# A change to a kernel

A Trainium2 kernel in raw Bass. Each change is traced through the code before it is run; then its result is given, and at the end why.

## The inputs

From the reference program:

~~~python
D_MODEL = 2048
BATCH = 1
SEQ = 256
DEPTH = 1
HEAD_DIM = 128
MIX_WIDTH = D_MODEL
A_HEADS = MIX_WIDTH // (2 * HEAD_DIM)
B_HEADS = MIX_WIDTH // (2 * HEAD_DIM)
A_WIDTH = A_HEADS * HEAD_DIM
B_WIDTH = B_HEADS * HEAD_DIM
DIFF_DIM = HEAD_DIM // 2
IN_WIDTH = 3 * A_WIDTH + 3 * B_WIDTH
DILATED_CONFIGS = ((128, 1), (512, 4), (2048, 16))
ROPE_THETA = 500000.0
ROPE_FRACTION = 4
D_FF = ((-(-8 * D_MODEL // 3) + 255) // 256) * 256
Q_BLOCK = 128
RMS_EPS = 1e-6
SUBLN_EPS = 1e-5
NEG_INF = -1e30
FOX_HEADS = 8
FOX_HD = 128
FOX_WIDTH = FOX_HEADS * FOX_HD
MLSTM_HEADS = 4
MLSTM_DQK = 128
MLSTM_DV = 256
MLSTM_QK_WIDTH = MLSTM_HEADS * MLSTM_DQK
MLSTM_V_WIDTH = MLSTM_HEADS * MLSTM_DV
MLSTM_CHUNK = 64
D_FF_2 = 5632
CONV_W = 3
EPS = 1e-6
OFF_FQ = 0
OFF_FK = OFF_FQ + FOX_WIDTH
OFF_FV = OFF_FK + FOX_WIDTH
OFF_FF = OFF_FV + FOX_WIDTH
OFF_MQ = OFF_FF + FOX_HEADS
OFF_MK = OFF_MQ + MLSTM_QK_WIDTH
OFF_MV = OFF_MK + MLSTM_QK_WIDTH
OFF_MO = OFF_MV + MLSTM_V_WIDTH
def setup_inputs(seed=0):
    out = dict(first_inputs(seed))
    for name, value in second_inputs(seed + 1).items():
        if name != "x":
            out[name + "_2"] = value
    return out
def setup_inputs(seed=0):
    import zlib
    import numpy as np
    out = dict(_drawn_inputs(seed))
    spreads = {}
    factors = {'lambda_qk': 8.0,
     'subln': 3.917,
     'norm_ffn': 3.302,
     'q_norm_g_2': 4.08,
     'k_norm_g_2': 3.201,
     'm_i_bias_2': 64.0,
     'conv_b_2': 4.135}
    for name, (base, spread) in spreads.items():
        noise = np.random.default_rng([zlib.crc32(name.encode()), seed]).standard_normal(out[name].shape)
        drawn = base * np.exp(spread * noise) if base else spread * noise
        out[name] = __import__('jax').numpy.asarray(drawn.astype(out[name].dtype))
    for name, factor in factors.items():
        out[name] = (out[name] * factor).astype(out[name].dtype)
    return out
~~~

## The kernel

This version passes the check below. Parts that the changes do not touch are left out, as marked.

~~~python
from contextlib import ExitStack
import math
import concourse.bass as bass
from concourse import mybir
F32 = mybir.dt.float32
F32R = mybir.dt.float32r
ALU = mybir.AluOpType
ACT = mybir.ActivationFunctionType
X = mybir.AxisListType.X
P = 128
D = 2048
S = 256
NT = S // P
KT = D // P
HEADS = 8
M_HEADS = 4
M_DV = 256
HALF = HEADS * P
# ... lines 19 to 24 left out
UK = 2
W = 512
NS = 4
WH = 384
C3 = 3 * HALF
THIRDS = (2048, 2048, FF - 4096)
OFF_GATES_F = C3
OFF_M = OFF_GATES_F + HEADS
OFF_GATES_IF = OFF_M + C3
OFF_GA = OFF_GATES_IF + 2 * M_HEADS
OFF_GM = OFF_GA + D
NG = HEADS + 2 * M_HEADS
# ... lines 37 to 39 left out
CONV_T = 2 * FF // P
# ... lines 41 to 74 left out
START_BANKS = (4, 5, 6, 7, 2, 3, 4, 5)
# ... lines 76 to 109 left out
        self.y_hi = one("y_hi")
        self.y_lo = one("y_lo")
def two_blocks(nc, a, out):
    ctx = ExitStack()
    with ctx:
        def sb(name, shape, dt=F32):
            return ctx.enter_context(nc.sbuf_tensor(name, [P, *shape], dt))
        def sem(name):
            return ctx.enter_context(nc.semaphore(name))
        x = sb("x", [NT, D])
        xT_hi, xT_lo = sb("xT_hi", [KT * S], F32R), sb("xT_lo", [KT * S], F32R)
        yT_hi, yT_lo = sb("yT_hi", [KT * S], F32R), sb("yT_lo", [KT * S], F32R)
        raw = [sb(f"raw{j}", [UK, W]) for j in range(NS)]
        w_hi = [sb(f"w_hi{j}", [UK, W], F32R) for j in range(NS)]
        w_lo = [sb(f"w_lo{j}", [UK, W], F32R) for j in range(NS)]
        z1, z2 = sb("z1", [NT, C3]), sb("z2", [NT, C3])
        ident, tri, ones = sb("ident", [P]), sb("tri", [P]), sb("ones", [P])
        causal = sb("causal", [3 * P])
        ln_count = sb("ln_count", [NT * S])
        rope_a = sb("rope_a", [2, NT * 2, 32])
        rope_b = sb("rope_b", [2, NT * 4, 16])
        gain = sb("gain", [N_GAIN])
        gain_qk = sb("gain_qk", [2])
        conv = sb("conv", [4 * CONV_T])
        gate_w = sb("gate_w", [KT, NG])
        gate_w_hi, gate_w_lo = sb("gate_w_hi", [KT, NG], F32R), sb("gate_w_lo", [KT, NG], F32R)
        gate_bias = sb("gate_bias", [NG])
        lam_t, minus_lam = sb("lam_t", [8]), sb("minus_lam", [1])
        minus_half = sb("minus_half", [NG])
        stage = sb("stage", [NT, 2, P])
        rot_u, rot_v = sb("rot_u", [P]), sb("rot_v", [P])
        qkT = sb("qkT", [2, S])
        prob = sb("prob", [NT * 2 * S])
        mix = sb("mix", [NT * S])
        pT = sb("pT", [2 * S])
        y = sb("y", [NT, S])
        junk = sb("junk", [W])
        neg_max, top = sb("neg_max", [NT, 2]), sb("top", [NT])
        den, rden = sb("den", [2, NT]), sb("rden", [2, NT])
        coef, floor = sb("coef", [NT]), sb("floor", [NT])
        head_ss, head_ms, head_rstd = sb("head_ss", [4]), sb("head_ms", [4]), sb("head_rstd", [4])
        eps_diff, eps_mlstm, eps_fox = (sb(n, [4]) for n in ("eps_diff", "eps_mlstm", "eps_fox"))
# ... lines 152 to 155 left out
        r_bc = prob[:, 0:S]
# ... lines 157 to 160 left out
        h_norm = prob[:, 2 * S:4 * S].rearrange("p (t n) -> p t n", t=NT)
        ps = [ctx.enter_context(nc.psum_tensor(f"ps{j}", [P, W], F32)) for j in range(8)]
        pair = (ps[0:2], ps[2:4])
        z1f, z2f = (z[:, :, :].rearrange("p t n -> p (t n)") for z in (z1, z2))
# ... lines 165 to 170 left out
        up_z = tiles4(z2f[:, 0:4 * S], S)
        tanh_z = tiles4(z2f[:, 4 * S:8 * S], S)
        tok_gate = z1f[:, 8 * (S + PAD):8 * (S + PAD) + NT * W].rearrange("p (t n) -> p t n", t=NT)
        tok_act = z2f[:, 0:NT * W].rearrange("p (t n) -> p t n", t=NT)
        tok_tanh = z2f[:, NT * W:2 * NT * W].rearrange("p (t n) -> p t n", t=NT)
        gain_final_bc = z2f[:, 8 * S:8 * S + D]
        fresh = [z2f[:, 2 * D + g * NT * W:2 * D + (g + 1) * NT * W].rearrange("p (t n) -> p t n", t=NT) for g in range(2)]
        merged = z1f[:, 0:NT * D].rearrange("p (t n) -> p t n", t=NT)
        gm_buf = z1f[:, NT * D:NT * (D + W)].rearrange("p (t n) -> p t n", t=NT)
        ga_buf = [[z2[:, 0, 0:W], z2[:, 1, 0:W]], [z2[:, 0, HALF:HALF + W], z2[:, 0, 2 * HALF:2 * HALF + W]],
                  [z1f[:, NT * (D + W):][:, t * W:(t + 1) * W] for t in range(NT)], [gm_buf[:, t, :] for t in range(NT)]]
        conv_rows = z2f[0:CONV_T, 0:4 * P].rearrange("p (j c) -> p j c", j=4)
# ... lines 183 to 185 left out
        sq_out0, sq_out1 = (v[:, D:3 * D].rearrange("p (t n) -> p t n", t=NT) for v in (z2f, z1f))
# ... lines 187 to 211 left out
        x2_ready, warm = sem("x2_ready"), sem("warm")
        stored = sem("stored")
        hb = HeadSems(sem, "diff", ("masked", "raw_max"))
        ha = HeadSems(sem, "dil", ("raw_max", "coef", "mixed", "sq", "ms", "rstd"))
        hm = HeadSems(sem, "mlstm", ("rope",))
        hf = HeadSems(sem, "fox", ("rope", "row_max", "coef", "mixed"))
        block = ctx.enter_context(nc.Block())
        ds = bass.ds
        def rows(w, k0=0, k1=None):
            r = w[k0:w.shape[0] if k1 is None else k1].rearrange("(u k p) n -> u p k n", k=UK, p=P)
            return [r[j] for j in range(r.shape[0])]
        def nothing(u):
# ... lines 224 to 232 left out
        def _(sp):
            sp.dma_start(gain_rows[0:KT, 0, :], a["norm_attn"][0].rearrange("(k c) -> k c", c=P)).then_inc(rows_landed, 16)
            sp.dma_start(ident[:], a["c_ident"]).then_inc(ident_landed, 16)
# ... lines 236 to 240 left out
            def load(n, i, step, src, width):
                sp.wait_ge(lo_ready, at(i, n + 1, step))
                sp.dma_start(raw[n % NS][:, :, 0:width], src).then_inc(raw_landed[n % NS], 16)
            def heads_turn(name, i, c0, behind=None):
                cols = a["w_in"][0][:, c0:c0 + C3].rearrange("(u k p) (c n) -> u k p c n", k=UK, p=P, c=3)
                n = PH[name][0]
                for g in range(2):
                    for u in range(8):
                        src = [cols[u][k][:, :, ds(at(i, g * P, 2 * P), P)] for k in range(UK)]
                        sp.wait_ge(lo_ready, at(i, n + 1, 16))
                        for k in range(UK):
                            sp.dma_start(raw[n % NS][:, k, 0:WH].rearrange("p (c n) -> p c n", c=3), src[k])\
# ... lines 253 to 256 left out
            def stream(name, loops, parts):
                step = sum(len(units) for units, _, _ in parts)
                with sp.Fori(0, loops) as i:
                    n = PH[name][0]
                    for units, col, width in parts:
                        c = col(i)
                        for u in units:
                            src = u[:, :, ds(c, width)]
                            load(n, i, step, src, width)
# ... lines 266 to 272 left out
            small += [(gain_rows[late:late + 1, 1, :], a["subln"]), (gain_rows[late + 1:late + 2, 1, :], a["q_norm_g_2"]),
# ... lines 274 to 276 left out
                     (tri[:], a["c_tri"]), (causal[:], a["c_causal"]),
# ... lines 278 to 285 left out
            def load_small(u):
                if u in X_BEHIND:
                    load_x(X_BEHIND.index(u) + 1)
                for dst, src in small[4 * (u - NS):4 * (u - NS) + 4] if u >= NS else ():
                    sp.dma_start(dst, src).then_inc(small_landed, 16)
            heads_turn("in_b", 0, C3, load_small)
            with sp.Fori(1, 4) as i:
                heads_turn("in_b", i, C3)
            with sp.Fori(0, 4) as i:
                heads_turn("in_a", i, 0)
            for i in range(2):
                for j in range(8):
                    n = PH["out_b"][0] + j
                    src, c = rows(w_out, HALF, D)[j % 4], (2 * i + j // 4) * W
                    if n < N_SPLIT and i == 0:
                        sp.wait_ge(lo_ready, n + 1)
                        for k in range(UK):
                            sp.dma_start(raw[n % NS][:, k, :], src[:, k, c:c + W]).then_inc(raw_landed[n % NS], 16)
                    else:
                        load(n, i, 8, src[:, :, c:c + W], W)
# ... lines 306 to 328 left out
            for g in range(4):
                cols = slice(g * W, (g + 1) * W)
                sp.wait_ge(by_dve, FREE + PH["ffn2_down2"][BY_DVE] + 2 * g + 2)
                sp.dma_start(out_v[:, :, cols], x[:, :, cols]).then_inc(stored, 16)
            sp.wait_ge(stored, 16 * 4)
        @block.tensor
        def _(pe):
            def by_token(acc, src, kt, n, k, width, first, last):
                hi, lo = src
                for t in range(NT):
                    q = slice(kt * S + t * P, kt * S + (t + 1) * P)
                    o = acc[t][:, 0:width]
                    pe.matmul(o, hi[:, q], w_hi[n % NS][:, k, 0:width], start=first, stop=False)
                    pe.matmul(o, hi[:, q], w_lo[n % NS][:, k, 0:width], start=False, stop=False)
                    mm = pe.matmul(o, lo[:, q], w_hi[n % NS][:, k, 0:width], start=False, stop=last)
                return mm
            def by_feature(acc, src, kt, n, k, first, last):
                hi, lo = (v[:, kt * S:(kt + 1) * S] for v in src)
                for f in range(4):
# ... lines 348 to 351 left out
                    mm = pe.matmul(o, w_lo[n % NS][:, k, c], hi, start=False, stop=last and f % 2 == 1)
                return mm
            def group(name, i, step, g, units, src, kt0, free, width=W, feature=False, ready=None, behind=nothing, u0=None, also=None):
# ... lines 355 to 358 left out
                for u in range(units):
# ... lines 360 to 363 left out
                    for k in range(UK):
                        j = u * UK + k
                        if feature:
                            mm = by_feature(pair[g], src, kt0 + j, n, k, j == 0, j == units * UK - 1)
                        else:
                            mm = by_token(pair[g], src, kt0 + j, n, k, width, j == 0, j == units * UK - 1)
                    mm.then_inc(slot_used, 1)
                    behind(u0 + u)
            def tiles_ready(base):
                return lambda u: pe.wait_ge(kt_lo, base + UK * (u + 1))
            def turn_qk(s, h):
                pe.wait_ge(s.staged, h.upto())
                if s is hm:
                    pe.wait_ge(hm.y_lo, h.num(2, FREE))
                for c in range(2):
                    for t in range(NT):
                        mm = pe.transpose(ps[4][:, c * S + t * P:c * S + (t + 1) * P], stage[:, t, c, :], ident[:])
                mm.then_inc(s.qk_T, 1)
            def turn_p(s, src, blocks):
                for j, c in enumerate(blocks):
                    mm = pe.transpose(ps[4][:, j * P:(j + 1) * P], src[:, c:c + P], ident[:])
                mm.then_inc(s.p_T, 1)
            def values(s, h, z, col, width, blocks):
                pe.wait_ge(s.pT, h.upto())
                if s is not hm:
                    pe.wait_ge(s.y_lo, h.num(1, FREE))
                for t in range(NT):
                    keys = [kt for kt in range(2) if (t, kt) in blocks]
                    for kt in keys:
                        j = blocks[t, kt]
                        mm = pe.matmul(ps[7][:, t * width:(t + 1) * width], pT[:, j * P:(j + 1) * P],
                                       z[:, kt, ds(col, width)], start=kt == keys[0], stop=kt == keys[-1])
                mm.then_inc(s.pv, 1)
            def turn_y(s, h, bank, c0, tiles):
                pe.wait_ge(s.y, h.upto(2))
                for e in range(tiles):
                    for t in range(NT):
                        c = c0 + e * S + t * P
                        mm = pe.transpose(bank[:, c:c + P], y[:, t, e * P:(e + 1) * P], ident[:])
                mm.then_inc(s.y_T, 1)
            FULL = {(t, kt): 2 * kt + t for t in range(NT) for kt in range(2)}
            FULL_SRC = [t * S + kt * P for kt in range(2) for t in range(NT)]
            CAUSAL = {(0, 0): 0, (1, 0): 1, (1, 1): 2}
            CAUSAL_SRC = [0, P, 2 * P]
            def start_T(j):
                for c in range(2):
                    for t in range(NT):
                        kt = 2 * j + c
                        mm = pe.transpose(ps[START_BANKS[j]][:, c * S + t * P:c * S + (t + 1) * P], x[:, t, kt * P:(kt + 1) * P], ident[:])
                mm.then_inc(kt_T, 1)
            def start_more(j):
                pe.wait_ge(x_landed[j // 2], 16)
                if START_BANKS[j] in START_BANKS[:j]:
                    pe.wait_ge(kt_lo, 2 * START_BANKS.index(START_BANKS[j]) + 2)
                start_T(j)
            pe.wait_ge(rows_landed, 16)
            pe.wait_ge(ident_landed, 16)
            pe.transpose(ps[0][:, 0:KT], gain_rows[0:KT, 0, :], ident[0:KT, 0:KT]).then_inc(rows_T, 1)
# ... lines 422 to 425 left out
            def diff_head(u, h):
                u_qk, u_scores, u_p, u_values, u_y = HEAD_STEPS
                if u == u_qk:
                    turn_qk(hb, h)
                if u == u_scores:
                    pe.wait_ge(hb.qkT, h.upto(2))
                    for t in range(NT):
                        for c in range(2):
                            e = slice(c * 64, (c + 1) * 64)
                            mm = pe.matmul(ps[5 + c][:, t * S:(t + 1) * S], qkT[e, 0, t * P:(t + 1) * P], qkT[e, 1, :],
                                           start=True, stop=True)
                            if t == NT - 1:
                                mm.then_inc(hb.scores, 1)
                if u == u_p:
                    pe.wait_ge(hb.mixed, h.upto(2))
                    turn_p(hb, mix, FULL_SRC)
                if u == u_values:
                    values(hb, h, z1, h.num(WH, 2 * P), P, FULL)
                if u == u_y:
                    turn_y(hb, h, ps[7], S, 1)
            def dil_head(u, h, at_units=HEAD_STEPS):
                u_qk, u_scores, u_p, u_values, u_y = at_units
                if u == u_qk:
                    turn_qk(ha, h)
                if u == u_scores:
                    pe.wait_ge(ha.qkT, h.upto(2))
                    for t in range(NT):
                        mm = pe.matmul(ps[5][:, t * S:(t + 1) * S], qkT[:, 0, t * P:(t + 1) * P], qkT[:, 1, :],
                                       start=True, stop=True)
                    mm.then_inc(ha.scores, 1)
                if u == u_p:
                    pe.wait_ge(ha.exps, h.upto(2))
                    turn_p(ha, prob, FULL_SRC)
                if u == u_values:
                    values(ha, h, z2, h.num(WH, 2 * P), P, FULL)
                if u == u_y:
                    turn_y(ha, h, ps[7], S, 1)
            def heads_turn(name, i, behind, ready=None):
                for g in range(2):
                    group(name, i, 16, g, 8, xT, 0, evac_free(by_act, name, BY_ACT, i, g), WH, ready=ready, behind=behind)
            def small_T():
# ... lines 467 to 469 left out
                pe.transpose(ps[4][:, 0:n_late], gain_rows[0:n_late, 1, :], ident[0:n_late, 0:n_late]).then_inc(rows_T, 1)
                for j in range(4):
                    mm = pe.transpose(ps[5][:, j * CONV_T:(j + 1) * CONV_T], conv_rows[:, j, :], ident[0:CONV_T, 0:CONV_T])
                mm.then_inc(rows_T, 1)
# ... lines 474 to 504 left out
            pe.wait_ge(hb.y_lo, FREE + HEADS)
# ... lines 506 to 509 left out
            def turn_x(q, base, summed=None):
                sem_, c0 = summed or (by_dve, FREE + SUMMED[base])
                pe.wait_ge(sem_, c0 + 2 * q + 2)
                pe.wait_ge(kt_lo, base + 4 * q - 4)
                for b in range(2):
                    for c in range(2):
                        for t in range(NT):
                            kt = 2 * b + c
                            mm = pe.transpose(ps[4 + 2 * (q % 2) + b][:, c * S + t * P:c * S + (t + 1) * P],
                                              fresh[q % 2][:, t, kt * P:(kt + 1) * P], ident[:])
                    mm.then_inc(kt_T, 1)
            def residual(name, units, src, kt0, base, summed=None, last=None, ready=None, also=None, first=nothing):
                for i in range(2):
                    def behind(u):
                        if i == 0:
                            first(u)
                        if u == 1 and i == 0 and last:
# ... lines 527 to 531 left out
                    for g in range(2):
                        group(name, i, 2 * units, g, units, src, kt0, evac_free(by_dve, name, BY_DVE, i, g),
                              ready=ready, behind=behind, also=also if g else None)
            residual("out_a", 4, yT, 0, KT, ready=lambda u: pe.wait_ge(ha.y_lo, FREE + UK * (u + 1)))
            def turn_act(up, fg, i):
                pe.wait_ge(by_dve, at(i, FREE + PH[up][BY_DVE], 4))
                pe.wait_ge(tok_lo, at(i, FREE + 2 * fg, 2))
                for f in range(4):
                    for t in range(NT):
                        mm = pe.transpose(ps[4 + f // 2][:, f % 2 * S + t * P:f % 2 * S + (t + 1) * P],
                                          tok_act[:, t, f * P:(f + 1) * P], ident[:])
                mm.then_inc(tok_T, 1)
            def ffn1():
                fg0 = 0
                for t, width in enumerate(THIRDS):
                    up, down, n_fg, units = f"ffn1_up{t}", f"ffn1_down{t}", width // W, width // (UK * P)
                    def up_turn(i, behind):
                        for g in range(2):
# ... lines 550 to 582 left out
            def gates():
                pe.wait_ge(gate_lo, 1)
                o = ps[4][0:NG, 0:S]
                for kt in range(KT):
# ... lines 587 to 589 left out
                    mm = pe.matmul(o, gate_w_lo[:, kt, :], xT_hi[:, c], start=False, stop=kt == KT - 1)
                mm.then_inc(gates_done, 1)
            def gates_back():
                pe.wait_ge(gates_copied, 1)
                for t in range(NT):
                    mm = pe.transpose(ps[5][:, t * NG:(t + 1) * NG], gates_T[:, t * P:(t + 1) * P], ident[0:NG, 0:NG])
                mm.then_inc(gates_done, 1)
            def cumulate():
                pe.wait_ge(log_f, 1)
                pe.matmul(ps[5][:, 0:NG], tri[:], lf[:, 0, :], start=True, stop=True)
                pe.matmul(ps[5][:, NG:2 * NG], ones[:], lf[:, 0, :], start=True, stop=False)
                pe.matmul(ps[5][:, NG:2 * NG], tri[:], lf[:, 1, :], start=False, stop=True).then_inc(cum_done, 1)
# ... lines 602 to 611 left out
            with pe.Fori(0, 4) as i:
                h = Head(i, 0, 1)
                def behind(u):
                    u_qk, u_scores, u_p, u_values, u_y = MLSTM_STEPS
                    if u == u_qk:
                        turn_qk(hm, h)
                    if u == 2:
                        pe.wait_ge(diag_ready, h.upto(2))
                        for kt in range(2):
                            mm = pe.matmul(ps[5][:, kt * P:(kt + 1) * P], ones[:], diag[:, kt, :], start=True, stop=True)
                        mm.then_inc(decay_bc, 1)
                    if u == u_scores:
                        pe.wait_ge(hm.qkT, h.upto(2))
                        for t, c, n in CAUSAL_COLS:
                            mm = pe.matmul(ps[6][:, c:c + n], qkT[:, 0, t * P:(t + 1) * P], qkT[:, 1, 0:n], start=True, stop=True)
                        mm.then_inc(hm.scores, 1)
                    if u == u_p:
                        pe.wait_ge(hm.mixed, h.upto(2))
                        turn_p(hm, mix, CAUSAL_SRC)
                    if u == u_values:
                        values(hm, h, z1, h.num(M_DV, HALF), M_DV, CAUSAL)
                    if u == u_y:
                        turn_y(hm, h, ps[4], 0, 2)
                for g in range(2):
                    group("in_f", i, 16, g, 8, xT, 0, evac_free(by_act, "in_f", BY_ACT, i, g), WH, behind=behind)
            def fox_head(u, h, at_units):
                u_qk, u_scores, u_p, u_values, u_y = at_units
                if u == u_qk:
                    turn_qk(hf, h)
                if u == u_scores:
                    pe.wait_ge(hf.qkT, h.upto(2))
                    pe.wait_ge(diag_ready, h.upto(2, 2 * M_HEADS + 2))
                    for t, c, n in CAUSAL_COLS:
                        pe.matmul(ps[6][:, c:c + n], qkT[:, 0, t * P:(t + 1) * P], qkT[:, 1, 0:n], start=True, stop=False)
                        for kt in range(t + 1):
                            mm = pe.matmul(ps[6][:, c + kt * P:c + (kt + 1) * P], ones[:], diag[:, kt, :],
                                           start=False, stop=kt == t)
                    mm.then_inc(hf.scores, 1)
                if u == u_p:
                    pe.wait_ge(hf.exps, h.upto(2))
                    turn_p(hf, prob, CAUSAL_SRC)
                if u == u_values:
                    values(hf, h, z2, h.num(P, 2 * HALF), P, CAUSAL)
                if u == u_y:
                    turn_y(hf, h, ps[7], S, 1)
            pe.wait_ge(hm.y_lo, FREE + 2 * M_HEADS)
            with pe.Fori(0, 4) as i:
                def behind(u):
                    fox_head(u, Head(i, 0, 1), FOX_M_STEPS)
                group("gate_m", i, 12, 0, 8, xT, 0, (by_act, at(i, FREE + PH["gate_m"][BY_ACT] - 2, 2)), behind=behind,
                      also=(hf.y_lo, Head(i, 0, 1).num(1, FREE)))
# ... lines 663 to 673 left out
            residual("proj_a", 4, yT, 0, *merge, ready=lambda u: pe.wait_ge(hf.y_lo, FREE + UK * (u + 1)),
                     also=(by_act, FREE + PH["proj_a"][BY_ACT]))
            residual("out2", 8, xT, 0, 4 * KT, last=merge, ready=tiles_ready(3 * KT))
            def broadcast_rstd():
                pe.wait_ge(r_diag, 2)
                for t in range(NT):
                    mm = pe.matmul(ps[4][:, t * P:(t + 1) * P], ones[:], diag[:, t, :], start=True, stop=True)
                mm.then_inc(r_bc_T, 1)
# ... lines 682 to 706 left out
        def _(act):
# ... lines 708 to 713 left out
            def turn(name, i, units, behind=nothing, width=W, ahead=True):
                for u in range(units):
                    if ahead or u + NS < units:
                        split(PH[name][0] + NS + u, i, units, width if u + NS < units else W)
                    behind(u)
# ... lines 719 to 721 left out
            def start_tile(kt):
# ... lines 723 to 725 left out
                nc.scalar.activation(xT_hi[:, kt * S:(kt + 1) * S], ps[START_BANKS[kt // 2]][:, kt % 2 * S:(kt % 2 + 1) * S],
# ... lines 727 to 752 left out
            def y_hi(s, h, bank, c0, tile0, tiles, scale):
                act.wait_ge(s.y_T, h.upto())
                for e in range(tiles):
                    nc.scalar.activation(yT_hi[:, ds(h.num(tiles * S, (tile0 + e) * S), S)], bank[:, c0 + e * S:c0 + (e + 1) * S],
                                         ACT.Copy, scale=scale(e)).then_inc(s.y_hi, 1)
            def diff_head(u, h):
                u_qk, u_scores, u_p, u_values, u_y = HEAD_STEPS
                if u == u_qk:
                    qk_out(hb, h, B_SCALE)
                if u == u_scores:
                    for c in range(2):
                        act.wait_ge(hb.row_max, h.upto(2, c + 1))
                        for t in range(NT):
                            nc.scalar.activation(prob[:, (2 * t + c) * S:(2 * t + c + 1) * S], ps[5 + c][:, t * S:(t + 1) * S],
                                                 ACT.Exp, bias=neg_max[:, t, c:c + 1],
                                                 accum_out=den[:, c, t:t + 1]).then_inc(hb.exps, 1)
                if u == u_p:
                    p_out(hb, h, 2 * S)
                if u == u_values:
                    squares(hb, h, P, rden[:, 0])
                if u == u_y:
                    y_hi(hb, h, ps[7], S, HEADS, 1, lambda e: gain[:, G_SUBLN:G_SUBLN + 1])
            def dil_head(u, h, at_units=HEAD_STEPS):
                u_qk, u_scores, u_p, _, u_y = at_units
                if u == u_qk:
                    qk_out(ha, h, 1.0)
                if u == u_scores:
                    act.wait_ge(ha.row_max, h.upto())
                    for t in range(NT):
                        nc.scalar.activation(prob[:, t * S:(t + 1) * S], mix[:, t * S:(t + 1) * S], ACT.Exp,
                                             bias=neg_max[:, 0, t:t + 1], accum_out=den[:, 0, t:t + 1]).then_inc(ha.exps, 1)
                if u == u_p:
                    p_out(ha, h, 2 * S)
                if u == u_y:
                    y_hi(ha, h, ps[7], S, 0, 1, lambda e: 1.0)
# ... lines 788 to 791 left out
            def behind(u):
# ... lines 793 to 803 left out
                heads_out(u, "in_b", 0, z1)
            turn("in_b", 0, 16, behind, WH)
            with act.Fori(1, 4) as i:
                def behind(u):
# ... lines 808 to 810 left out
                    heads_out(u, "in_b", i, z1)
                turn("in_b", i, 16, behind, WH)
            act.wait_ge(gain_ready, 3)
            def behind(u):
# ... lines 815 to 817 left out
                heads_out(u, "in_a", 0, z2)
            turn("in_a", 0, 16, behind, WH)
            with act.Fori(1, 4) as i:
                def behind(u):
# ... lines 822 to 824 left out
                    heads_out(u, "in_a", i, z2)
                turn("in_a", i, 16, behind, WH)
# ... lines 827 to 829 left out
            turn("out_b", 0, 8, behind)
            turn("out_b", 1, 8)
            def row_squares(name, q, e):
                act.wait_ge(by_dve, FREE + PH[name][BY_DVE] + 2 * q + 2)
                for t in range(NT):
                    act.wait_ge(part_sq, FREE + 8 * e + 2 * q + t)
                    nc.scalar.activation(junk[:], fresh[q % 2][:, t, :], ACT.Square, accum_out=part_ss[:, t, q:q + 1]).then_inc(part_sq, 1)
# ... lines 837 to 843 left out
            def residual(name, units, base, dst, gain0, e=None, also=nothing):
                for i in range(2):
# ... lines 846 to 855 left out
                    turn(name, i, 2 * units, behind)
            residual("out_a", 4, KT, xT_hi, G_FFN, 0)
            def ffn1():
                fg0 = 0
                for t, width in enumerate(THIRDS):
# ... lines 861 to 875 left out
                    turn(up, 0, 16, behind)
                    with act.Fori(1, n_fg) as i:
# ... lines 878 to 882 left out
                        turn(up, i, 16, behind)
# ... lines 884 to 888 left out
                    else:
                        for i in range(2):
                            turn(down, i, 2 * units, first if i == 0 else nothing)
                    fg0 += n_fg
            ffn1()
            def m_out(u, i, scales, func):
                for g in range(2):
                    if u == (8 if g == 0 else 15):
                        evac("in_m", i, g, z1, at(i, g * W, 2 * W), W, scales, func)
# ... lines 898 to 910 left out
            turn("in_m", 0, 16, behind)
            turn("in_m", 1, 16, lambda u: m_out(u, 1, rstd2, ACT.Copy))
# ... lines 913 to 932 left out
            turn("in_m", 2, 16, behind)
            with act.Fori(0, 4) as i:
                h = Head(i, 0, 1)
                def behind(u):
                    u_qk, _, u_p, u_values, u_y = MLSTM_STEPS
                    if u == u_qk:
                        qk_out(hm, h, HEAD_SCALE)
                    if u == 4:
                        act.wait_ge(hm.row_max, h.upto())
                        for t, c, n in CAUSAL_COLS:
                            nc.scalar.activation(prob[:, c:c + n], mix[:, c:c + n], ACT.Exp, bias=neg_max[:, 0, t:t + 1]).then_inc(hm.exps, 1)
# ... lines 944 to 946 left out
                    if u == u_p:
                        p_out(hm, h, 3 * P)
                    if u == u_values:
                        squares(hm, h, M_DV, rden[:, 0])
                    if u == u_y:
                        y_hi(hm, h, ps[4], 0, HEADS, 2, lambda e: gain[:, ds(h.num(2, G_M + e), 1)])
                    for g in range(2):
                        if u == 8 * g + 7:
                            evac("in_f", i, g, z2, at(i, g * WH, 2 * WH), WH, rstd2)
                turn("in_f", i, 16, behind, WH)
            def fox_head(u, h, at_units):
                u_qk, u_scores, u_p, _, u_y = at_units
                if u == 0:
                    act.wait_ge(hf.ms, h.num(1, FREE))
                    for t in range(NT):
                        for c in range(2):
                            nc.scalar.activation(junk[:, (2 * t + c) * P:(2 * t + c + 1) * P], z2[:, t, ds(h.num(P, c * HALF), P)], ACT.Square,
                                                 accum_out=head_ss[:, 2 * t + c:2 * t + c + 1]).then_inc(hf.sq, 1)
                if u == u_qk:
                    qk_out(hf, h, gain_qk[:, 1:2])
                if u == u_scores:
                    act.wait_ge(hf.raw_max, h.upto(2))
                    for t, c, n in CAUSAL_COLS:
                        nc.scalar.activation(prob[:, c:c + n], mix[:, c:c + n], ACT.Exp, bias=neg_max[:, 0, t:t + 1],
                                             accum_out=den[:, 0, t:t + 1]).then_inc(hf.exps, 1)
                if u == u_p:
                    p_out(hf, h, 3 * P)
                if u == u_y:
                    y_hi(hf, h, ps[7], S, 0, 1, lambda e: 1.0)
            with act.Fori(0, 4) as i:
# ... lines 977 to 981 left out
                turn("gate_m", i, 12, behind)
            act.wait_ge(by_dve, FREE + PH["gate_a"][BY_DVE])
            for i in range(2):
# ... lines 985 to 989 left out
                turn("gate_a", i, 16, behind)
# ... lines 991 to 995 left out
            def ffn2():
                fg0 = 0
                for t, width in enumerate(THIRDS):
# ... lines 999 to 1022 left out
                    turn(up, 0, 16, behind)
                    with act.Fori(1, n_fg) as i:
# ... lines 1025 to 1028 left out
                        turn(up, i, 16, behind)
# ... lines 1030 to 1032 left out
                    for i in range(2):
                        turn(down, i, 2 * units, behind if i == 0 else nothing, ahead=t < 2 or i == 0)
# ... lines 1035 to 1037 left out
        def _(dve):
# ... lines 1039 to 1045 left out
            def turn(name, i, units, behind=nothing, width=W, ahead=True, before=nothing):
                for u in range(units):
                    before(u)
                    if ahead or u + NS < units:
                        split(PH[name][0] + NS + u, i, units, width if u + NS < units else W)
                    behind(u)
# ... lines 1052 to 1054 left out
            def start_tiles(u):
                for kt in (2 * u, 2 * u + 1):
                    dve.wait_ge(kt_hi, 2 * u + 2)
                    c = slice(kt * S, (kt + 1) * S)
                    v.scalar_tensor_tensor(xT_lo[:, c], ps[START_BANKS[kt // 2]][:, kt % 2 * S:(kt % 2 + 1) * S],
# ... lines 1060 to 1090 left out
            def y_lo(s, h, bank, c0, tile0, tiles, scale):
                dve.wait_ge(s.y_hi, h.upto(tiles))
                for e in range(tiles):
                    c = ds(h.num(tiles * S, (tile0 + e) * S), S)
                    v.scalar_tensor_tensor(yT_lo[:, c], bank[:, c0 + e * S:c0 + (e + 1) * S], scale(e), f32(yT_hi[:, c]),
                                           ALU.mult, ALU.subtract).then_inc(s.y_lo, 1)
            def diff_head(u, h):
                _, u_scores, _, _, u_y = HEAD_STEPS
                if u == u_scores:
                    for c in range(2):
                        dve.wait_ge(hb.scores, h.upto(2, c + 1))
                        v.tensor_reduce(neg_max[:, :, c], ps[5 + c][:, :].rearrange("p (t s) -> p t s", t=NT), X, ALU.max,
                                        negate=True).then_inc(hb.row_max, 1)
                    dve.wait_ge(hb.exps, h.upto(4))
                    v.reciprocal(rden[:], den[:]).then_inc(hb.rden, 1)
                    dve.wait_ge(hb.rden, h.upto())
                    v.scalar_tensor_tensor(coef[:], rden[:, 1, :], minus_lam[:], den[:, 0, :], ALU.mult, ALU.mult).then_inc(hb.coef, 1)
                    dve.wait_ge(hb.coef, h.upto(2, 1))
                    for t in range(NT):
                        c0, c1 = (prob[:, (2 * t + c) * S:(2 * t + c + 1) * S] for c in range(2))
                        v.scalar_tensor_tensor(mix[:, t * S:(t + 1) * S], c1, coef[:, t:t + 1], c0, ALU.mult, ALU.add).then_inc(hb.mixed, 1)
                if u == u_y - 2:
                    dve.wait_ge(hb.rstd, h.upto())
                    v.scalar_tensor_tensor(coef[:], rden[:, 0, :], P ** 0.5, head_rstd[:, 0:NT], ALU.mult, ALU.mult).then_inc(hb.coef, 1)
                    dve.wait_ge(hb.coef, h.upto(2))
                    y_out(hb, h, P, coef)
                if u == u_y:
                    y_lo(hb, h, ps[7], S, HEADS, 1, lambda e: gain[:, G_SUBLN:G_SUBLN + 1])
            def dil_head(u, h, at_units=HEAD_STEPS):
                _, u_scores, _, _, u_y = at_units
                if u == u_scores:
                    dve.wait_ge(ha.scores, h.upto())
                    v.scalar_tensor_tensor(mix[:], ps[5][:], HEAD_SCALE, ln_count[:], ALU.mult, ALU.add).then_inc(ha.masked, 1)
                    dve.wait_ge(ha.masked, h.upto())
                    v.tensor_reduce(neg_max[:, 0, :], mix[:].rearrange("p (t s) -> p t s", t=NT), X, ALU.max,
                                    negate=True).then_inc(ha.row_max, 1)
                if u == u_y - 2:
                    dve.wait_ge(ha.exps, h.upto(2))
                    v.reciprocal(rden[:, 0, :], den[:, 0, :]).then_inc(ha.rden, 1)
                    dve.wait_ge(ha.rden, h.upto())
                    dve.wait_ge(ha.pv, h.upto())
                    y_out(ha, h, P, rden[:, 0])
# ... lines 1133 to 1174 left out
            def add_fresh(name, q, units, e):
# ... lines 1176 to 1179 left out
                for t in range(NT):
                    v.tensor_tensor(fresh[g][:, t, :], x[:, t, q * W:(q + 1) * W], pair[g][t][:], ALU.add).then_inc(by_dve, 1)
# ... lines 1182 to 1300 left out
            with dve.Fori(0, 4) as i:
                h = Head(i, 0, 1)
                def decay_diag():
                    for t in range(NT):
                        v.tensor_scalar(diag[:, t, :], ident[:], a_gate[:, t, ds(h.num(), 1)], None, ALU.mult).then_inc(diag_ready, 1)
                def decay_max():
                    dve.wait_ge(decay_bc, h.upto())
                    for t, c, n in CAUSAL_COLS:
                        v.tensor_tensor(mix[:, c:c + n], ps[5][:, 0:n], causal[:, c:c + n], ALU.add).then_inc(hm.masked, 1)
                    for t, c, n in CAUSAL_COLS:
                        dve.wait_ge(hm.masked, h.upto(2, t + 1))
                        v.tensor_reduce(top[:, t:t + 1], mix[:, c:c + n], X, ALU.max).then_inc(hm.raw_max, 1)
                    dve.wait_ge(hm.raw_max, h.upto(2))
                    v.tensor_scalar(neg_max[:, 0, :], top[:], 0.0, -1.0, ALU.max, ALU.mult).then_inc(hm.row_max, 1)
                def weigh():
                    dve.wait_ge(hm.exps, h.upto(2))
                    dve.wait_ge(hm.scores, h.upto())
                    for t, c, n in CAUSAL_COLS:
                        v.tensor_tensor_reduce(out=mix[:, c:c + n], in0=ps[6][:, c:c + n], in1=prob[:, c:c + n], scale=1.0, scalar=0.0,
                                               op0=ALU.mult, op1=ALU.add, accum_out=den[:, 0, t:t + 1]).then_inc(hm.mixed, 1)
                    dve.wait_ge(hm.mixed, h.upto(2))
# ... lines 1322 to 1326 left out
                    v.reciprocal(rden[:, 0, :], den[:, 0, :]).then_inc(hm.rden, 1)
                def result():
                    dve.wait_ge(hm.rstd, h.upto())
                    v.scalar_tensor_tensor(coef[:], rden[:, 0, :], M_DV ** 0.5, head_rstd[:, 0:NT], ALU.mult, ALU.mult).then_inc(hm.coef, 1)
                    dve.wait_ge(hm.coef, h.upto())
                    for t in range(NT):
                        v.tensor_scalar(h_norm[:, t, :], ps[7][:, t * M_DV:(t + 1) * M_DV], coef[:, t:t + 1], None, ALU.mult).then_inc(norm_step, 1)
                    for t in range(NT):
                        dve.wait_ge(norm_step, h.upto(2, t + 1))
                        v.scalar_tensor_tensor(y[:, t, :], z1[:, t, ds(h.num(M_DV, D), M_DV)], 1.0, h_norm[:, t, :], ALU.add, ALU.mult).then_inc(hm.y, 1)
# ... lines 1337 to 1349 left out
            def fox_head(u, h, at_units):
                _, u_scores, _, u_values, u_y = at_units
                if u == 0:
                    for t in range(NT):
                        v.tensor_scalar(diag[:, t, :], ident[:], f_sum[:, t, ds(h.num(), 1)], -1.0, ALU.mult, ALU.mult).then_inc(diag_ready, 1)
                if u == u_scores:
                    dve.wait_ge(hf.scores, h.upto())
                    for t, c, n in CAUSAL_COLS:
                        v.scalar_tensor_tensor(mix[:, c:c + n], ps[6][:, c:c + n], f_sum[:, t, ds(h.num(), 1)], causal[:, c:c + n],
                                               ALU.add, ALU.add).then_inc(hf.masked, 1)
                    for t, c, n in CAUSAL_COLS:
                        dve.wait_ge(hf.masked, h.upto(2, t + 1))
                        v.tensor_reduce(neg_max[:, 0, t:t + 1], mix[:, c:c + n], X, ALU.max, negate=True).then_inc(hf.raw_max, 1)
                if u == u_values:
                    dve.wait_ge(hf.exps, h.upto(2))
                    v.reciprocal(rden[:, 0, :], den[:, 0, :]).then_inc(hf.rden, 1)
                    dve.wait_ge(hf.rden, h.upto())
                    dve.wait_ge(hf.pv, h.upto())
# ... lines 1368 to 1384 left out
            def merge_a(q):
# ... lines 1386 to 1388 left out
                for t in range(NT):
                    v.scalar_tensor_tensor(fresh[g][:, t, :], ga_buf[q][t], 1.0, pair[g][t][:], ALU.add, ALU.mult).then_inc(by_dve, 1)
                for t in range(NT):
                    dve.wait_ge(by_dve, FREE + PH["proj_a"][BY_DVE] + 2 * q + t + 1)
                    v.tensor_tensor(fresh[g][:, t, :], fresh[g][:, t, :], merged[:, t, q * W:(q + 1) * W], ALU.add).then_inc(fresh_ready, 1)
# ... lines 1394 to 1401 left out
            def ffn2():
                r_both = r_bc.unsqueeze(1).to_broadcast([P, 2, S])
                def rstd_diag():
                    dve.wait_ge(rstd_ready, 5)
                    for t in range(NT):
                        v.tensor_scalar(diag[:, t, :], ident[:], rstd[:, t:t + 1], None, ALU.mult).then_inc(r_diag, 1)
# ... lines 1408 to 1485 left out
        def _(pool):
            g_ = nc.gpsimd
            g_.memset(ones[:], 1.0).then_inc(const_set, 1)
# ... lines 1489 to 1499 left out
            def factor(n, dst):
                g_.tensor_scalar(ms[:], ss[:], 1.0 / D, RMS_EPS, ALU.mult, ALU.add).then_inc(ms_ready, 1)
# ... lines 1502 to 1505 left out
            def rope_head(s, h, phase, z, table, heads4, rot):
# ... lines 1507 to 1509 left out
                g_.tensor_copy(stage[:].rearrange("p t c n -> p t (c n)"), z[:, :, ds(h.num(WH), 2 * P)]).then_inc(s.rope, 1)
# ... lines 1511 to 1529 left out
            pool.wait_ge(hb.qk_T, FREE + HEADS)
            with pool.Fori(0, 8) as i:
                rope_head(ha, Head(i, 0, 1), "in_a", z2, rope_a, 1, 32)
            def keep(name):
                with pool.Fori(0, 2) as i:
                    for g in range(2):
                        pool.wait_ge(by_dve, at(i, FREE + PH[name][BY_DVE] + 2 * g + 2, 4))
                        g_.tensor_copy(x[:, :, ds(i * (2 * W) + g * W, W)], fresh[g]).then_inc(x_kept, 1)
# ... lines 1538 to 1554 left out
            pool.wait_ge(ha.qk_T, FREE + HEADS)
            with pool.Fori(0, 4) as i:
                h = Head(i, 0, 1)
                pool.wait_ge(hm.qk_T, h.num(1, FREE))
                src = z1[:, :, 0:2 * M_HEADS * P].rearrange("p t (c n) -> p t c n", c=2)[:, :, :, ds(h.num(P), P)]
                g_.tensor_copy(stage[:], src).then_inc(hm.staged, 1)
                head_factor(hm, h, NT, 2, eps_mlstm)
            pool.wait_ge(hm.qk_T, FREE + M_HEADS)
            with pool.Fori(0, 8) as i:
                h = Head(i, 0, 1)
                head_factor(hf, h, 4, 4, eps_fox)
                pool.wait_ge(hf.rstd, h.upto())
                pool.wait_ge(hf.qk_T, h.num(1, FREE))
                z = z2[:, :, :].rearrange("p t (c n) -> p t c n", c=3)[:, :, 0:2, ds(h.num(P), P)]
                r = head_rstd[:].rearrange("p (t c) -> p t c", t=NT).unsqueeze(3).to_broadcast([P, NT, 2, P])
                g_.tensor_tensor(stage[:], z, r, ALU.mult).then_inc(hf.staged, 1)
# ... lines 1571 to 1576 left out
def _tables():
# ... lines 1578 to 1587 left out
    def rope(rot, copies):
# ... lines 1589 to 1591 left out
        both = [np.concatenate([c, c], 1), np.concatenate([-s, s], 1)]
# ... lines 1593 to 1615 left out
~~~

## The check

Each version is built for the chip and then run in the instruction-level simulator with its race detector on. The run must end, and the outputs must be finite and agree with the reference within bounds. A version can fail by a data race, a semaphore race, a deadlock, NaN or inf, wrong values, a read of memory that it has not written, or a refusal by the build. The simulator fills memory that was never written with NaN and refuses most reads of bytes that still belong to an earlier tile.

## Change 1, to the kernel above

~~~diff
--- before.py
+++ after.py
@@ -114,16 +114,23 @@
     with ctx:
         def sb(name, shape, dt=F32):
             return ctx.enter_context(nc.sbuf_tensor(name, [P, *shape], dt))
+        def rounded_view(name, shape, offset):
+            return nc.alloc_sbuf_tensor_at(name, [P, *shape], F32R, offset=offset)
+        def both(name, shape):
+            offset = -(-nc.sbuf_base // 32) * 32
+            return sb(name, shape), rounded_view(name + "_bits", shape, offset)
         def sem(name):
             return ctx.enter_context(nc.semaphore(name))
-        x = sb("x", [NT, D])
+        x, x_bits = both("x", [NT, D])
         xT_hi, xT_lo = sb("xT_hi", [KT * S], F32R), sb("xT_lo", [KT * S], F32R)
         yT_hi, yT_lo = sb("yT_hi", [KT * S], F32R), sb("yT_lo", [KT * S], F32R)
         raw = [sb(f"raw{j}", [UK, W]) for j in range(NS)]
         w_hi = [sb(f"w_hi{j}", [UK, W], F32R) for j in range(NS)]
         w_lo = [sb(f"w_lo{j}", [UK, W], F32R) for j in range(NS)]
-        z1, z2 = sb("z1", [NT, C3]), sb("z2", [NT, C3])
-        ident, tri, ones = sb("ident", [P]), sb("tri", [P]), sb("ones", [P])
+        z1 = sb("z1", [NT, C3])
+        z2, z2_bits = both("z2", [NT, C3])
+        ident, ident_bits = both("ident", [P])
+        tri, ones = sb("tri", [P]), sb("ones", [P])
         causal = sb("causal", [3 * P])
         ln_count = sb("ln_count", [NT * S])
         rope_a = sb("rope_a", [2, NT * 2, 32])
@@ -136,13 +143,13 @@
         gate_bias = sb("gate_bias", [NG])
         lam_t, minus_lam = sb("lam_t", [8]), sb("minus_lam", [1])
         minus_half = sb("minus_half", [NG])
-        stage = sb("stage", [NT, 2, P])
+        stage, stage_bits = both("stage", [NT, 2, P])
         rot_u, rot_v = sb("rot_u", [P]), sb("rot_v", [P])
         qkT = sb("qkT", [2, S])
-        prob = sb("prob", [NT * 2 * S])
-        mix = sb("mix", [NT * S])
+        prob, prob_bits = both("prob", [NT * 2 * S])
+        mix, mix_bits = both("mix", [NT * S])
         pT = sb("pT", [2 * S])
-        y = sb("y", [NT, S])
+        y, y_bits = both("y", [NT, S])
         junk = sb("junk", [W])
         neg_max, top = sb("neg_max", [NT, 2]), sb("top", [NT])
         den, rden = sb("den", [2, NT]), sb("rden", [2, NT])
@@ -174,6 +181,9 @@
         tok_act = z2f[:, 0:NT * W].rearrange("p (t n) -> p t n", t=NT)
         tok_tanh = z2f[:, NT * W:2 * NT * W].rearrange("p (t n) -> p t n", t=NT)
         gain_final_bc = z2f[:, 8 * S:8 * S + D]
+        z2_bits_f = z2_bits[:, :, :].rearrange("p t n -> p (t n)")
+        tok_act_bits = z2_bits_f[:, 0:NT * W].rearrange("p (t n) -> p t n", t=NT)
+        fresh_bits = [z2_bits_f[:, 2 * D + g * NT * W:2 * D + (g + 1) * NT * W].rearrange("p (t n) -> p t n", t=NT) for g in range(2)]
         fresh = [z2f[:, 2 * D + g * NT * W:2 * D + (g + 1) * NT * W].rearrange("p (t n) -> p t n", t=NT) for g in range(2)]
         merged = z1f[:, 0:NT * D].rearrange("p (t n) -> p t n", t=NT)
         gm_buf = z1f[:, NT * D:NT * (D + W)].rearrange("p (t n) -> p t n", t=NT)
@@ -333,6 +343,8 @@
             sp.wait_ge(stored, 16 * 4)
         @block.tensor
         def _(pe):
+            def turn(out, bits):
+                return pe.transpose(out.bitcast(F32R), bits, ident_bits[:])
             def by_token(acc, src, kt, n, k, width, first, last):
                 hi, lo = src
                 for t in range(NT):
@@ -377,11 +389,11 @@
                     pe.wait_ge(hm.y_lo, h.num(2, FREE))
                 for c in range(2):
                     for t in range(NT):
-                        mm = pe.transpose(ps[4][:, c * S + t * P:c * S + (t + 1) * P], stage[:, t, c, :], ident[:])
+                        mm = turn(ps[4][:, c * S + t * P:c * S + (t + 1) * P], stage_bits[:, t, c, :])
                 mm.then_inc(s.qk_T, 1)
             def turn_p(s, src, blocks):
                 for j, c in enumerate(blocks):
-                    mm = pe.transpose(ps[4][:, j * P:(j + 1) * P], src[:, c:c + P], ident[:])
+                    mm = turn(ps[4][:, j * P:(j + 1) * P], src[:, c:c + P])
                 mm.then_inc(s.p_T, 1)
             def values(s, h, z, col, width, blocks):
                 pe.wait_ge(s.pT, h.upto())
@@ -399,7 +411,7 @@
                 for e in range(tiles):
                     for t in range(NT):
                         c = c0 + e * S + t * P
-                        mm = pe.transpose(bank[:, c:c + P], y[:, t, e * P:(e + 1) * P], ident[:])
+                        mm = turn(bank[:, c:c + P], y_bits[:, t, e * P:(e + 1) * P])
                 mm.then_inc(s.y_T, 1)
             FULL = {(t, kt): 2 * kt + t for t in range(NT) for kt in range(2)}
             FULL_SRC = [t * S + kt * P for kt in range(2) for t in range(NT)]
@@ -409,7 +421,7 @@
                 for c in range(2):
                     for t in range(NT):
                         kt = 2 * j + c
-                        mm = pe.transpose(ps[START_BANKS[j]][:, c * S + t * P:c * S + (t + 1) * P], x[:, t, kt * P:(kt + 1) * P], ident[:])
+                        mm = turn(ps[START_BANKS[j]][:, c * S + t * P:c * S + (t + 1) * P], x_bits[:, t, kt * P:(kt + 1) * P])
                 mm.then_inc(kt_T, 1)
             def start_more(j):
                 pe.wait_ge(x_landed[j // 2], 16)
@@ -438,7 +450,7 @@
                                 mm.then_inc(hb.scores, 1)
                 if u == u_p:
                     pe.wait_ge(hb.mixed, h.upto(2))
-                    turn_p(hb, mix, FULL_SRC)
+                    turn_p(hb, mix_bits, FULL_SRC)
                 if u == u_values:
                     values(hb, h, z1, h.num(WH, 2 * P), P, FULL)
                 if u == u_y:
@@ -455,7 +467,7 @@
                     mm.then_inc(ha.scores, 1)
                 if u == u_p:
                     pe.wait_ge(ha.exps, h.upto(2))
-                    turn_p(ha, prob, FULL_SRC)
+                    turn_p(ha, prob_bits, FULL_SRC)
                 if u == u_values:
                     values(ha, h, z2, h.num(WH, 2 * P), P, FULL)
                 if u == u_y:
@@ -515,8 +527,8 @@
                     for c in range(2):
                         for t in range(NT):
                             kt = 2 * b + c
-                            mm = pe.transpose(ps[4 + 2 * (q % 2) + b][:, c * S + t * P:c * S + (t + 1) * P],
-                                              fresh[q % 2][:, t, kt * P:(kt + 1) * P], ident[:])
+                            mm = turn(ps[4 + 2 * (q % 2) + b][:, c * S + t * P:c * S + (t + 1) * P],
+                                              fresh_bits[q % 2][:, t, kt * P:(kt + 1) * P])
                     mm.then_inc(kt_T, 1)
             def residual(name, units, src, kt0, base, summed=None, last=None, ready=None, also=None, first=nothing):
                 for i in range(2):
@@ -538,8 +550,8 @@
                 pe.wait_ge(tok_lo, at(i, FREE + 2 * fg, 2))
                 for f in range(4):
                     for t in range(NT):
-                        mm = pe.transpose(ps[4 + f // 2][:, f % 2 * S + t * P:f % 2 * S + (t + 1) * P],
-                                          tok_act[:, t, f * P:(f + 1) * P], ident[:])
+                        mm = turn(ps[4 + f // 2][:, f % 2 * S + t * P:f % 2 * S + (t + 1) * P],
+                                          tok_act_bits[:, t, f * P:(f + 1) * P])
                 mm.then_inc(tok_T, 1)
             def ffn1():
                 fg0 = 0
@@ -627,7 +639,7 @@
                         mm.then_inc(hm.scores, 1)
                     if u == u_p:
                         pe.wait_ge(hm.mixed, h.upto(2))
-                        turn_p(hm, mix, CAUSAL_SRC)
+                        turn_p(hm, mix_bits, CAUSAL_SRC)
                     if u == u_values:
                         values(hm, h, z1, h.num(M_DV, HALF), M_DV, CAUSAL)
                     if u == u_y:
@@ -649,7 +661,7 @@
                     mm.then_inc(hf.scores, 1)
                 if u == u_p:
                     pe.wait_ge(hf.exps, h.upto(2))
-                    turn_p(hf, prob, CAUSAL_SRC)
+                    turn_p(hf, prob_bits, CAUSAL_SRC)
                 if u == u_values:
                     values(hf, h, z2, h.num(P, 2 * HALF), P, CAUSAL)
                 if u == u_y:
~~~

### Trace

1. The diff, in order.
 - New helpers: `rounded_view` places an F32R tensor at a given offset. `both` computes `-(-nc.sbuf_base // 32) * 32`, then allocates the F32 tensor and the F32R view.
 - `x`, `z2`, `ident`, `stage`, `prob`, `mix` and `y` get `_bits` twins; the statements holding `z1, z2` and `ident, tri, ones` are split.
 - `z2_bits_f`, `tok_act_bits` and `fresh_bits` are views of `z2_bits`.
 - A tensor-queue helper `turn(out, bits)` transposes with `out.bitcast(F32R)` and `ident_bits`.
 - `turn_qk` (bank 4), `turn_p` (bank 4), `turn_y` (bank 7 or 4), `start_T` (banks 4 to 7, 2, 3), `turn_x` (banks 4 to 7) and `turn_act` (banks 4, 5) call it.
 - The four callers of `turn_p` pass `mix_bits` or `prob_bits`. No semaphore, wait or loop changes.

2. Does each twin lie on its tensor? In `both`, `offset` is evaluated before `return sb(name, shape), rounded_view(...)`, and the tuple is evaluated left to right. So the offset is the aligned base before the F32 allocation. For `x` the shape is `[P, 2, 2048]`, 16384 bytes per partition, and the view has the same shape at 4 bytes per element. The match requires that the context allocator starts a tensor at the next 32-byte multiple. Before `stage` come tensors such as `minus_lam` of 4 bytes and `minus_half` of NG = 8 + 8 = 16 floats, 64 bytes. The allocator's rounding is not printed; a 32-byte rule makes the two agree everywhere, and the explicit rounding in the helper corresponds to such a rule. This is a residual risk, not a fault shown.

3. Could a view consume space or be overwritten by the next tensor? `alloc_sbuf_tensor_at` takes its offset, and `sb` calls afterwards continue from the allocator's base. If the base stays where `sb` left it, the next tensor starts after the F32 tensor, hence after the twin too. The F32 tensors keep their sizes and their relative order: z1, z2, ident, tri, ones. No F32 tensor is added, so the layout does not grow.

4. View arithmetic. `z2_bits` has NT * C3 = 2 * 3072 = 6144 elements. `fresh_bits[0]` is 4096 to 5120 and `fresh_bits[1]` is 5120 to 6144, ending exactly at the tensor's end. `fresh` uses the same expressions on `z2f`. `tok_act_bits` is 0 to 1024, as `tok_act`. In `turn_x`, q = 0 and 2 read group 0, q = 1 and 3 group 1, with kt = 0..3 covering 512 columns. In `turn_act`, f = 0..3 covers the same width. All indices agree with the F32 names.

5. Who writes the bytes before each first read?
 - `ident_bits`: the load `sp.dma_start(ident[:], a["c_ident"]).then_inc(ident_landed, 16)`, met by `pe.wait_ge(ident_landed, 16)` ahead of the first transpose on this queue.
 - `x_bits`: the `x` loads; `start_more` waits on `x_landed[j // 2]` before `start_T(j)`.
 - `stage_bits`: GpSimd writes `stage` and increments `s.staged`; `turn_qk` begins with `pe.wait_ge(s.staged, h.upto())`.
 - `mix_bits`: `hb.mixed` or `hm.mixed` at `h.upto(2)`; both rows or tiles increment it. `prob_bits`: `ha.exps` or `hf.exps` at `h.upto(2)`.
 - `y_bits`: `pe.wait_ge(s.y, h.upto(2))`.
 - `fresh_bits`: `sem_, c0` at `c0 + 2 * q + 2`; for q = 0 that is both tiles, for q = 3 all eight.
 - `tok_act_bits`: `by_dve` at `FREE + PH[up][BY_DVE]` plus 4 per trip.
 Every wait survives, and the bytes are ordered whichever name carries them. That ordering is by semaphore, so it does not depend on the builder knowing of the alias.

6. Reuse in the other direction: could a writer overtake a read through the new name? The transposes still increment `s.qk_T`, `s.p_T`, `s.y_T`, `kt_T`, `tok_T` on the last matmul of the group. The Trainium skill's tensor-engine page states that matmuls start and complete in program order, so the last one's increment covers the earlier ones. For `stage`, `rope_head` and the later loops wait on `qk_T`, for example `pool.wait_ge(hm.qk_T, h.num(1, FREE))`. Closed by the unchanged increments.

7. Operand legality. The helper gives output, data and identity all F32R, so no transpose mixes dtypes. The Trainium skill's PSUM page says a transpose writes the input dtype uncast; the F32R output matches. The bank bytes are still 4 per element: `turn_p` with four blocks fills 4 * 128 * 4 = 2048 bytes, one bank. Readers use the F32 handles `ps[j]`, so ScalarE and VectorE see float32. The remaining transposes, such as `pe.transpose(ps[0][:, 0:KT], gain_rows[0:KT, 0, :], ident[0:KT, 0:KT])`, keep F32 for both inputs; gates and conv rows likewise.

8. Would the builder object to F32R operands whose producers never rounded to F32R? The kernel's `xT_hi` and `w_hi` are separate F32R tensors written by engines, so a producer check is conceivable. Here the F32R twins are separate named tensors with no writer under that name, and all writes go to the F32 handles, so a check that goes by tensor has no unrounded producer to find. A check by address could refuse. The printed lines show no such check.

9. Values. Could the F32R pass lose low bits? The split in `start_tiles` subtracts `f32(xT_hi)` from the bank to form `xT_lo`, so truncation here would lose the low part. Transposition moves the element uncast according to the page cited, so the banks hold the full float32 words. Identity entries 0 and 1 are exact in any format.

10. Names: `turn` within `_(pe)` is local; ACT and DVE define their own `turn` in their functions. The printed tensor code calls no older `turn`. `both` in `_tables` belongs to another function.

11. Weighing. No ordering changed and every twin reads bytes that a kept wait covers. The riskiest new access is the read through `fresh_bits` and `stage_bits`, placed by computed offsets; it is closed by the identical index expressions, `pe.wait_ge(sem_, c0 + 2 * q + 2)` and `pe.wait_ge(s.staged, h.upto())`. The remaining doubts are a build refusal over F32R operands or the allocator's alignment, neither supported by a printed line. The forecast is that the version passes.

Verdict before the run: it passes the check (chance of passing: 80 in 100).

### Result

The version read memory that it had not written, or went out of bounds.

~~~text
RuntimeError: Attempt to read data for sbuf tensor ident_bits_51 (id: 28) accessed memory that's potentially conflicting with
  - ident (line 116, 
~~~

## Why change 1 failed

Another version passed the same check. Against the failing version (the hunks that bear on the fault; one other is left out):

~~~diff
--- before.py
+++ after.py
@@ -114,23 +114,16 @@
     with ctx:
         def sb(name, shape, dt=F32):
             return ctx.enter_context(nc.sbuf_tensor(name, [P, *shape], dt))
-        def rounded_view(name, shape, offset):
-            return nc.alloc_sbuf_tensor_at(name, [P, *shape], F32R, offset=offset)
-        def both(name, shape):
-            offset = -(-nc.sbuf_base // 32) * 32
-            return sb(name, shape), rounded_view(name + "_bits", shape, offset)
         def sem(name):
             return ctx.enter_context(nc.semaphore(name))
-        x, x_bits = both("x", [NT, D])
+        x = sb("x", [NT, D])
         xT_hi, xT_lo = sb("xT_hi", [KT * S], F32R), sb("xT_lo", [KT * S], F32R)
         yT_hi, yT_lo = sb("yT_hi", [KT * S], F32R), sb("yT_lo", [KT * S], F32R)
         raw = [sb(f"raw{j}", [UK, W]) for j in range(NS)]
         w_hi = [sb(f"w_hi{j}", [UK, W], F32R) for j in range(NS)]
         w_lo = [sb(f"w_lo{j}", [UK, W], F32R) for j in range(NS)]
-        z1 = sb("z1", [NT, C3])
-        z2, z2_bits = both("z2", [NT, C3])
-        ident, ident_bits = both("ident", [P])
-        tri, ones = sb("tri", [P]), sb("ones", [P])
+        z1, z2 = sb("z1", [NT, C3]), sb("z2", [NT, C3])
+        ident, tri, ones = sb("ident", [P]), sb("tri", [P]), sb("ones", [P])
         causal = sb("causal", [3 * P])
         ln_count = sb("ln_count", [NT * S])
         rope_a = sb("rope_a", [2, NT * 2, 32])
@@ -143,13 +136,13 @@
         gate_bias = sb("gate_bias", [NG])
         lam_t, minus_lam = sb("lam_t", [8]), sb("minus_lam", [1])
         minus_half = sb("minus_half", [NG])
-        stage, stage_bits = both("stage", [NT, 2, P])
+        stage = sb("stage", [NT, 2, P])
         rot_u, rot_v = sb("rot_u", [P]), sb("rot_v", [P])
         qkT = sb("qkT", [2, S])
-        prob, prob_bits = both("prob", [NT * 2 * S])
-        mix, mix_bits = both("mix", [NT * S])
+        prob = sb("prob", [NT * 2 * S])
+        mix = sb("mix", [NT * S])
         pT = sb("pT", [2 * S])
-        y, y_bits = both("y", [NT, S])
+        y = sb("y", [NT, S])
         junk = sb("junk", [W])
         neg_max, top = sb("neg_max", [NT, 2]), sb("top", [NT])
         den, rden = sb("den", [2, NT]), sb("rden", [2, NT])
@@ -181,9 +174,6 @@
         tok_act = z2f[:, 0:NT * W].rearrange("p (t n) -> p t n", t=NT)
         tok_tanh = z2f[:, NT * W:2 * NT * W].rearrange("p (t n) -> p t n", t=NT)
         gain_final_bc = z2f[:, 8 * S:8 * S + D]
-        z2_bits_f = z2_bits[:, :, :].rearrange("p t n -> p (t n)")
-        tok_act_bits = z2_bits_f[:, 0:NT * W].rearrange("p (t n) -> p t n", t=NT)
-        fresh_bits = [z2_bits_f[:, 2 * D + g * NT * W:2 * D + (g + 1) * NT * W].rearrange("p (t n) -> p t n", t=NT) for g in range(2)]
         fresh = [z2f[:, 2 * D + g * NT * W:2 * D + (g + 1) * NT * W].rearrange("p (t n) -> p t n", t=NT) for g in range(2)]
         merged = z1f[:, 0:NT * D].rearrange("p (t n) -> p t n", t=NT)
         gm_buf = z1f[:, NT * D:NT * (D + W)].rearrange("p (t n) -> p t n", t=NT)
@@ -343,8 +334,6 @@
             sp.wait_ge(stored, 16 * 4)
         @block.tensor
         def _(pe):
-            def turn(out, bits):
-                return pe.transpose(out.bitcast(F32R), bits, ident_bits[:])
             def by_token(acc, src, kt, n, k, width, first, last):
                 hi, lo = src
                 for t in range(NT):
@@ -389,11 +378,11 @@
                     pe.wait_ge(hm.y_lo, h.num(2, FREE))
                 for c in range(2):
                     for t in range(NT):
-                        mm = turn(ps[4][:, c * S + t * P:c * S + (t + 1) * P], stage_bits[:, t, c, :])
+                        mm = pe.transpose(ps[4][:, c * S + t * P:c * S + (t + 1) * P], stage[:, t, c, :], ident[:])
                 mm.then_inc(s.qk_T, 1)
             def turn_p(s, src, blocks):
                 for j, c in enumerate(blocks):
-                    mm = turn(ps[4][:, j * P:(j + 1) * P], src[:, c:c + P])
+                    mm = pe.transpose(ps[4][:, j * P:(j + 1) * P], src[:, c:c + P], ident[:])
                 mm.then_inc(s.p_T, 1)
             def values(s, h, z, col, width, blocks):
                 pe.wait_ge(s.pT, h.upto())
@@ -411,7 +400,7 @@
                 for e in range(tiles):
                     for t in range(NT):
                         c = c0 + e * S + t * P
-                        mm = turn(bank[:, c:c + P], y_bits[:, t, e * P:(e + 1) * P])
+                        mm = pe.transpose(bank[:, c:c + P], y[:, t, e * P:(e + 1) * P], ident[:])
                 mm.then_inc(s.y_T, 1)
             FULL = {(t, kt): 2 * kt + t for t in range(NT) for kt in range(2)}
             FULL_SRC = [t * S + kt * P for kt in range(2) for t in range(NT)]
@@ -421,7 +410,7 @@
                 for c in range(2):
                     for t in range(NT):
                         kt = 2 * j + c
-                        mm = turn(ps[START_BANKS[j]][:, c * S + t * P:c * S + (t + 1) * P], x_bits[:, t, kt * P:(kt + 1) * P])
+                        mm = pe.transpose(ps[START_BANKS[j]][:, c * S + t * P:c * S + (t + 1) * P], x[:, t, kt * P:(kt + 1) * P], ident[:])
                 mm.then_inc(kt_T, 1)
             def start_more(j):
                 pe.wait_ge(x_landed[j // 2], 16)
@@ -450,7 +439,7 @@
                                 mm.then_inc(hb.scores, 1)
                 if u == u_p:
                     pe.wait_ge(hb.mixed, h.upto(2))
-                    turn_p(hb, mix_bits, FULL_SRC)
+                    turn_p(hb, mix, FULL_SRC)
                 if u == u_values:
                     values(hb, h, z1, h.num(WH, 2 * P), P, FULL)
                 if u == u_y:
@@ -467,7 +456,7 @@
                     mm.then_inc(ha.scores, 1)
                 if u == u_p:
                     pe.wait_ge(ha.exps, h.upto(2))
-                    turn_p(ha, prob_bits, FULL_SRC)
+                    turn_p(ha, prob, FULL_SRC)
                 if u == u_values:
                     values(ha, h, z2, h.num(WH, 2 * P), P, FULL)
                 if u == u_y:
@@ -527,8 +516,8 @@
                     for c in range(2):
                         for t in range(NT):
                             kt = 2 * b + c
-                            mm = turn(ps[4 + 2 * (q % 2) + b][:, c * S + t * P:c * S + (t + 1) * P],
-                                              fresh_bits[q % 2][:, t, kt * P:(kt + 1) * P])
+                            mm = pe.transpose(ps[4 + 2 * (q % 2) + b][:, c * S + t * P:c * S + (t + 1) * P],
+                                              fresh[q % 2][:, t, kt * P:(kt + 1) * P], ident[:])
                     mm.then_inc(kt_T, 1)
             def residual(name, units, src, kt0, base, summed=None, last=None, ready=None, also=None, first=nothing):
                 for i in range(2):
@@ -550,8 +539,8 @@
                 pe.wait_ge(tok_lo, at(i, FREE + 2 * fg, 2))
                 for f in range(4):
                     for t in range(NT):
-                        mm = turn(ps[4 + f // 2][:, f % 2 * S + t * P:f % 2 * S + (t + 1) * P],
-                                          tok_act_bits[:, t, f * P:(f + 1) * P])
+                        mm = pe.transpose(ps[4 + f // 2][:, f % 2 * S + t * P:f % 2 * S + (t + 1) * P],
+                                          tok_act[:, t, f * P:(f + 1) * P], ident[:])
                 mm.then_inc(tok_T, 1)
             def ffn1():
                 fg0 = 0
@@ -639,7 +628,7 @@
                         mm.then_inc(hm.scores, 1)
                     if u == u_p:
                         pe.wait_ge(hm.mixed, h.upto(2))
-                        turn_p(hm, mix_bits, CAUSAL_SRC)
+                        turn_p(hm, mix, CAUSAL_SRC)
                     if u == u_values:
                         values(hm, h, z1, h.num(M_DV, HALF), M_DV, CAUSAL)
                     if u == u_y:
@@ -661,7 +650,7 @@
                     mm.then_inc(hf.scores, 1)
                 if u == u_p:
                     pe.wait_ge(hf.exps, h.upto(2))
-                    turn_p(hf, prob_bits, CAUSAL_SRC)
+                    turn_p(hf, prob, CAUSAL_SRC)
                 if u == u_values:
                     values(hf, h, z2, h.num(P, 2 * HALF), P, CAUSAL)
                 if u == u_y:
~~~

The message names a read through `ident_bits` that meets memory of `ident`. `both` returns `sb(name, shape), rounded_view(name + "_bits", shape, offset)`: an F32 tensor, then a second tensor object from `nc.alloc_sbuf_tensor_at` at the offset meant for it. `ident` is filled by `sp.dma_start(ident[:], a["c_ident"])`. No line writes `ident_bits`. The added `turn` passes `ident_bits[:]` to the transpose, so the first transpose through it reads bytes that belong to the live tensor `ident` under another name, and the simulator stops there.

The rule comes from the check's text (most reads of bytes that still belong to an earlier tile are refused) and from the message. It goes by which tensor owns the bytes read, not by semaphore. The other twins are built alike; the message names none of them.

The passing version removes `both`, `turn` and every `_bits` read, so each transpose reads the tensor that was written, with `ident[:]`. That cures the cause by giving up the F32R transposes.

On a chip the waits printed order the same bytes, and the Trainium skill's PSUM page says transposes write the input dtype uncast. If the offset equals the F32 tensor's start, only the checker objects; not run.

The trace in hindsight. Step 5 went wrong: "the bytes are ordered whichever name carries them". It tested ordering by semaphore and took the F32 writer as the writer of the twin. The question was who writes the bytes under the new name, and the code answers it: `ident` has a load, `ident_bits` has none. Set beside the check's sentence on bytes that still belong to an earlier tile, that forecasts the refusal before the run.

Step 8 came within a line of it, stating "separate named tensors with no writer under that name", but used the fact only to dismiss a build refusal. Step 2 asked whether each twin lies on its tensor and treated exact overlap as the safe case; the read of `ident`'s bytes through the overlapping `ident_bits` is what the simulator refuses. Step 11 named `fresh_bits` and `stage_bits` as riskiest and counted the kept waits as closing them, and passed over `ident_bits`, where a wait does not change which tensor owns the bytes. Its list of remaining doubts held only a build refusal and the alignment, and left out the simulator's own refusal, which the check's text prints. The index arithmetic of step 4 and the waits quoted in step 5 hold on recount.

To carry over. When a change lays a second named SBUF tensor over a live one to change its dtype, look for a write under the new name before its first read; for most reads, correct semaphores on the old name do not satisfy a simulator that tracks memory by tensor.
